# A change to a kernel

A Trainium2 kernel in raw Bass. Each change is traced through the code before it is run; then its result is given, and at the end why.

## The inputs

From the reference program:

~~~python
D_MODEL = 1024
BATCH = 1
SEQ = 512
DEPTH = 1
EPS = 1e-6
GLA_HEADS = 4
GLA_DK = 48
GLA_DV = 96
GLA_GATE_RANK = 16
GLA_GATE_NORM = 16.0
GLA_CHUNK = 64
DSA_HEADS = 6
DSA_DH = 64
IDX_HEADS = 4
IDX_DIM = 32
TOPK_MAX = 256
QUERY_BLOCK = 128
POOL_GROUPS = 4
POOL_GC = 64
POOL_WINDOWS = (2, 4, 8, 16)
REL_BUCKETS = 32
REL_MAX_DIST = 128
GLA_W = GLA_HEADS * GLA_DV
DSA_W = DSA_HEADS * DSA_DH
POOL_W = POOL_GROUPS * POOL_GC
D_MIX = GLA_W + DSA_W + POOL_W
IN_SIZES = (
    GLA_HEADS * GLA_DK,
    GLA_HEADS * GLA_DK,
    GLA_W,
    GLA_GATE_RANK,
    GLA_W,
    DSA_W,
    DSA_W,
    DSA_W,
    DSA_W,
    IDX_HEADS * IDX_DIM,
    IDX_DIM,
    IDX_HEADS,
    POOL_W,
    POOL_W,
)
IN_COLS = sum(IN_SIZES)
CHUNK = 64
D_CONV = D_MODEL
CONV_WIDTH = 31
D_SGU = D_MODEL
SGU_BLOCK = 128
SGU_GROUPS = 8
SGU_GROUP_DIM = D_SGU // SGU_GROUPS
D_IN = 2 * D_CONV + 2 * D_SGU + 2 * D_MODEL
N_EXPERTS = 32
TOP_K = 4
D_EXPERT = D_MODEL
SWIGLU_LIMIT = 7.0
SSD_CONV = 5
def setup_inputs(seed=0):
    out = dict(first_inputs(seed))
    for name, value in second_inputs(seed + 1).items():
        if name != "x":
            out[name + "_2"] = value
    for name, value in third_inputs(seed + 2).items():
        if name != "x":
            out[name + "_3"] = value
    return out
def setup_inputs(seed=0):
    import zlib
    import numpy as np
    out = dict(_drawn_inputs(seed))
    spreads = {}
    factors = {'rel_bias': 3.653,
     'b_in_2': 8.0,
     'conv_b_2': 6.629,
     'ln_a_g_2': 4.221,
     'ln_a_b_2': 8.0,
     'b_a_2': 6.771,
     'ln_v_g_2': 6.066,
     'ln_v_b_2': 8.0,
     'b_s_2': 2.95,
     'b_b_2': 7.835,
     'b_out_2': 2.959,
     'b_router_2': 4.763,
     'b_gu_2': 8.0,
     'b_dn_2': 7.074,
     'norm_mlp_w_3': 7.411,
     'd_skip_3': 64.0,
     'hg_norm_w_3': 21.168,
     'dt_bias_3': 3.712,
     'a_log_3': 3.621,
     'ssd_norm_w_3': 7.639}
    for name, (base, spread) in spreads.items():
        noise = np.random.default_rng([zlib.crc32(name.encode()), seed]).standard_normal(out[name].shape)
        drawn = base * np.exp(spread * noise) if base else spread * noise
        out[name] = __import__('jax').numpy.asarray(drawn.astype(out[name].dtype))
    for name, factor in factors.items():
        out[name] = (out[name] * factor).astype(out[name].dtype)
    return out
~~~

## The kernel

This version passes the check below. Parts that the changes do not touch are left out, as marked.

~~~python
import math
from contextlib import ExitStack
import numpy as np
import concourse.bass as bass
from concourse import mybir
ACT = mybir.ActivationFunctionType
ALU = mybir.AluOpType
AX = mybir.AxisListType.X
F32 = mybir.dt.float32
U32 = mybir.dt.uint32
P = 128
T = 512
D = 1024
KT = D // P
# ... lines 15 to 17 left out
GLA_H, GLA_DK, GLA_DV, GLA_RANK, GLA_CHUNK = 4, 48, 96, 16, 64
DSA_H, DSA_DH, IDX_H, IDX_DIM = 6, 64, 4, 32
# ... lines 20 to 25 left out
HALF = 512
# ... lines 27 to 33 left out
def constant_parts():
    i = np.arange(P)
    row, col = i[:, None], i[None, :]
# ... lines 37 to 62 left out
    at, where = 0, {}
# ... lines 64 to 78 left out
        self.bank = [ctx.enter_context(nc.psum_tensor(f"bank{i}", [P, 512], F32)) for i in range(8)]
        self.stage_n = 0
    def columns(self, name):
        at, n = column_places()[0][name]
        return self.table[:, at:at + n]
    def const(self, name, rows=P):
        at, n = self.where[name]
        return self.consts[0:rows, at:at + n]
def clear_used(nc, used):
# ... lines 88 to 91 left out
            n += 1
        nc.gpsimd.sem_clear(range(used[0], used[0] + n))
        del used[:n]
# ... lines 95 to 101 stand in the diff
    ctx.callback(USED.extend, [s.num for s in out])
    return out
def bufs(nc, ctx, prefix, **shapes):
    out = []
    for name, shape in shapes.items():
        out.append(ctx.enter_context(nc.sbuf_tensor(f"{prefix}_{name}", list(shape), F32)))
    return out
def columns(vector, n=P):
    return vector.rearrange("(t p) -> p t", p=n)
class Stream:
    def __init__(self, core, ctx, name, slots, pieces, side=None, first=None):
# ... lines 113 to 150 left out
class SevenProducts:
    HT = T // 2
    def __init__(self, core, ctx, stream, name, units, places, values, eager=(0,), whole=()):
# ... lines 154 to 156 left out
        self.count = 4 * len(units)
# ... lines 158 to 184 left out
    def split(self, n):
        return sum(m not in self.whole for m in range(n))
    def wait_product(self, engine, n, p):
        at = self.order(n).index(p)
# ... lines 189 to 251 left out
        at = self.split(n)
# ... lines 253 to 297 left out
        at = self.split(n)
# ... lines 299 to 303 left out
        tt = self.nc.vector.tensor_tensor
        (a11, a12), (a21, a22) = self.quadrants(self.weights_of(dve, n), n)
        s1, s2, s3, s4 = (self.S[:, n % 2, i] for i in range(4))
        at = self.split(n)
# ... lines 308 to 316 left out
        tt, at = self.nc.vector.tensor_tensor, 4 * self.sums_of[u]
# ... lines 318 to 339 left out
        tt, part = self.nc.vector.tensor_tensor, self.half_sum[:, n % 2, :]
        other = self.units[n // 4]["into"](2 * n + 1)
        at = self.split(n)
# ... lines 343 to 352 left out
        tt, part = self.nc.vector.tensor_tensor, self.half_sum[:, n % 2, :]
# ... lines 354 to 362 left out
def seven_products(core, ctx, stream, name, units, values, normed=(), places=None):
# ... lines 364 to 428 left out
        self.nc, self.parts, self.ones, self.places, self.bank = nc, parts, ones, places, bank
        self.count = sum(w.shape[1] // HALF for _, w, _ in parts)
# ... lines 431 to 473 left out
    def copy(self, act):
        act.wait_ge(self.turned, self.count)
        at = 0
        for _, w, out in self.parts:
            n = w.shape[1] // P
            self.nc.scalar.copy(out[:, 0:n], self.bank[:, at:at + n]).then_inc(self.copied, 1)
            at += n
def bcast_rows(row, n=P):
# ... lines 482 to 489 left out
    at, where = 0, {}
# ... lines 491 to 504 left out
        loaded, vectors_zeroed, vectors_loaded, turned, copied, ones_set, columns_turned, small = sems(
            nc, ctx, *(f"lx_{s}" for s in ("loaded", "vectors_zeroed", "vectors_loaded", "turned", "copied", "ones",
                                           "columns_turned", "small")))
        block = ctx.enter_context(nc.Block())
        parts = []
        for name, (at, n) in where.items():
# ... lines 511 to 592 left out
    def __init__(self, core, ctx, name, src, dst, ones, scratch, gain, bias=None, centre=False, func=None, eps=EPS,
                 ready=None, rstd=None, banks=(0, 1)):
        nc = core.nc
        self.core, self.src, self.dst, self.ones, self.gain, self.bias = core, src, dst, ones, gain, bias
# ... lines 597 to 620 left out
        nc, ones = self.core.nc, self.ones
# ... lines 622 to 630 left out
        nc, ones = self.core.nc, self.ones
# ... lines 632 to 713 left out
        self.nc, self.x, self.dst, self.ones, self.gain = nc, x, dst, ones, gain
# ... lines 715 to 744 left out
        vec = self.nc.vector
# ... lines 746 to 756 left out
        vec.scalar_tensor_tensor(out=self.rstd[:], in0=self.spread_ps[:], scalar=1.0 / D, in1=self.rstd[:], op0=ALU.mult,
                                 op1=ALU.add).then_inc(self.varied, 1)
# ... lines 759 to 763 left out
        vec = self.nc.vector
# ... lines 765 to 785 left out
        func(self.first, self.first, ACT.Exp, scale=-0.5).then_inc(self.first_inverted, 1)
# ... lines 787 to 824 left out
    B = core.bank
# ... lines 826 to 842 left out
        hidden, wh, wrow, top = bufs(nc, ctx, "sel", hidden=[P, P], wh=[P, TT, IDX_H], wrow=[IDX_H, T], top=[P, 8])
# ... lines 844 to 954 left out
            def after(instruction):
                dve.wait_ge(step, steps.by(instruction))
# ... lines 957 to 1000 left out
    B = core.bank
    CH = T // GLA_CHUNK
    C = GLA_CHUNK
    gq, gk, gv, gz, gate = (to[n] for n in ("gq", "gk", "gv", "gz", "ggate"))
# ... lines 1005 to 1011 left out
        loaded, zeroed, pe_done, act_done, dve_done, chained = sems(
            nc, ctx, "gla_loaded", "gla_zeroed", "gla_product", "gla_scalar", "gla_vector", "gla_state")
# ... lines 1014 to 1154 left out
def dsa_attend(core, to, ident, spare, bias, flip, windows, pick, y, pool_mix):
    nc = core.nc
    B = core.bank
    dq, dk, dv, gate = (to[n] for n in ("dq", "dk", "dv", "dgate"))
    units = [(t, h) for t in range(TT) for h in range(DSA_H)]
    N = len(units)
    with ExitStack() as ctx:
        R = 3
# ... lines 1163 to 1227 left out
            def after(instruction):
                dve.wait_ge(step, steps.by(instruction))
# ... lines 1230 to 1279 left out
class PoolMix:
    def __init__(self, core, ctx, to, pool_w, pool_scale, y):
        nc = core.nc
        self.core, self.u, self.gate, self.y = core, to["pu"], to["pgate"], y
# ... lines 1284 to 1287 left out
        self.loaded, self.step, self.pooled, self.mixed, self.scaled = sems(
            nc, ctx, "pool_loaded", "pool_step", "pool_pooled", "pool_mixed", "pool_scaled")
# ... lines 1290 to 1295 left out
    def sums(self, dve):
# ... lines 1297 to 1299 left out
        def after(instruction):
            dve.wait_ge(self.step, steps.by(instruction))
# ... lines 1302 to 1306 left out
        for k, window in enumerate(WINDOWS):
            tile, row = k // 2, 64 * (k % 2)
# ... lines 1309 to 1335 left out
def mix_out(core, xT, y_gla, y_dsa, y_pool):
    nc = core.nc
    B = core.bank
    parts = [(y_gla, h, GLA_DV) for h in range(4)] + [(y_dsa, k, P) for k in range(3)] + [(y_pool, k, P) for k in range(2)]
    with ExitStack() as ctx:
# ... lines 1341 to 1348 left out
        def _(pe):
            pieces = [stream.take(pe) for _ in range(3)]
            weights = [(w, j) for w in pieces for j in range(w.shape[1])]
# ... lines 1352 to 1390 left out
ALPHA = 2.0 ** 0.25
N_EXPERTS, TOP_K, D_EXPERT = 32, 4, 1024
SWIGLU_LIMIT, SWIGLU_ALPHA = 7.0, 1.702
# ... lines 1394 to 1399 stand in the diff
    B = core.bank
    evict = [evict] * passes if isinstance(evict, tuple) else evict
    with ExitStack() as ctx:
        copied = dict(zip(("scalar", "vector"), sems(nc, ctx, f"{name}_by_scalar", f"{name}_by_vector")))
# ... lines 1404 to 1455 left out
        biased, done = sems(nc, ctx, f"{name}_biased", f"{name}_done")
# ... lines 1457 to 1466 left out
    B = core.bank
# ... lines 1468 to 1471 left out
    bank = lambda n: B[n % 8 if n < SIX else (n - SIX) % 6]
# ... lines 1473 to 1599 left out
    B = core.bank
# ... lines 1601 to 1603 left out
        loaded = core.gating_loaded
# ... lines 1605 to 1691 left out
        (sums,) = bufs(nc, ctx, "ao", sums=[P, 4, T])
# ... lines 1693 to 1701 left out
    B = core.bank
# ... lines 1703 to 1751 left out
def second_block(core, a, xT, hT, ident, ones, early_ctx):
    nc = core.nc
    c = second_columns(core)
    mod = core.mod2
    finish_modulation(core, "mod2", mod, c["b_mod"])
# ... lines 1757 to 1763 stand in the diff
    NE = N_EXPERTS
    SH = [P, TT, NE]
    wr, br, number, upto, part = gate
# ... lines 1767 to 1777 stand in the diff
                                              "chosen", "counted", "expert_known", "listed", "steps_known",
                                              "first_known", "first_picked", "first_out")))
        xb1, xb2 = first_operands(hT)
# ... lines 1781 to 1783 left out
        nth, pos, _, inside, _ = place_tables(hT)
# ... lines 1785 to 1857 left out
        def _(dve):
# ... lines 1859 to 1861 left out
            def after(instruction):
                dve.wait_ge(step, steps.by(instruction))
            tt, wide = nc.vector.tensor_tensor, lambda ap, shape: ap.to_broadcast(shape)
# ... lines 1865 to 1909 left out
            after(nc.vector.tensor_scalar(split[:], n_big[:], float(P), None, ALU.mult))
            after(tt(beyond, met[:, :, 1:2], split[:, 1:2].unsqueeze(1).to_broadcast([P, TT, 1]), ALU.subtract))
            for t in range(TT):
# ... lines 1913 to 1918 stand in the diff
            after(tt(more[:], upto_small[:, NE - 1:NE], upto_big[:, NE - 1:NE], ALU.subtract))
            after(nc.vector.tensor_scalar(passed[:], upto_small[:], 2.0, -2.0, ALU.mult, ALU.add))
            after(tt(passed[:], passed[:], wide(more[:], [P, NE]), ALU.is_le))
            after(tt(passed[:], passed[:], n_small[:], ALU.mult))
            after(nc.vector.memset(passed[:, 0:2], 0.0))
# ... lines 1924 to 1951 stand in the diff
    xb2 = spare[:, 5:7, :].rearrange("p a (k c) -> p (a k) c", c=P)
    return xb1, xb2
def place_tables(spare):
# ... lines 1955 to 1961 stand in the diff
    C = SMALL
    gu, dn, gu_v, dn_v, gu_loaded, dn_loaded = weights
    parts = (slice(0, C), slice(C, 2 * C))
    big_v = rows_dram[0:SMALL_AT + 2 * P, :].rearrange("(b c) d -> b c d", c=P)
# ... lines 1966 to 1972 stand in the diff
        htm = dn[:, 1].rearrange("p (t d) -> p t d", t=TT)
        first_hidT2 = spare[:, 5:7, :].rearrange("p a t -> p (a t)")
        placed = 16 * TT * TOP_K
        hidT1, hidT2, yb1, yb2 = rows1.rearrange("p (j h c) -> p j h c", h=2, c=C), rows2, hid1, hid2
        gu_used = [sems(nc, ctx, *(f"moe_gu_used{x}{q}" for q in range(4))) for x in range(2)]
# ... lines 1978 to 1994 stand in the diff
        def _(sp):
            def load_gu(x, i, quarters=range(4)):
                e = expert_of(sp, x, i + 1)
                for q in quarters:
                    sp.wait_ge(gu_used[x][q], i + 1)
                    sp.dma_start(gu[:, 4 * x + q], gu_v[bass.ds(e, 1), :, 2 * q:2 * q + 2, :].rearrange(
                        "a p k n -> (a p) k n")).then_inc(gu_loaded[x][q], 16)
            def load_dn(x, i, used, parts=range(2)):
                e = expert_of(sp, x, i)
                for c in parts:
                    if used is not None:
                        sp.wait_ge(dn_used[c], used)
                    sp.dma_start(dn[:, c].rearrange("p (k n) -> p k n", n=D), dn_v[
                        bass.ds(e, 1), :, 4 * c:4 * c + 4, :].rearrange("a p k n -> (a p) k n")).then_inc(dn_loaded[c], 16)
# ... lines 2009 to 2015 left out
            last = last_of(sp)
            with sp.Fori(1, last) as i:
                load_gu(0, i)
# ... lines 2019 to 2026 stand in the diff
                pool.wait_ge(rows_known, TT * (j + 1))
                for t in range(TT):
# ... lines 2029 to 2032 left out
        def _(pe):
# ... lines 2034 to 2038 left out
            def turn_rows2(i):
                pe.wait_ge(rows2_loaded, 16 * i)
                turn(rows2, (5, 6), rows2_turned)
            def turn_rows1(i):
                pe.wait_ge(rows1_loaded, 32 * i)
                turn(rows1, (7,), rows1_turned)
            def turn_hid2(i, first):
                pe.wait_ge(hid2_made, 2 * i + 2)
# ... lines 2047 to 2055 stand in the diff
                    pe.wait_ge(xb2_made, 2 * i)
                    pe.wait_ge(read_out, 3 * i)
                for q in range(4):
                    pe.wait_ge(gu_loaded[0][q], 16 * i + 16)
                    for n in range(4):
                        if q == 0 and n == 2 and not first:
                            pe.wait_ge(yb2_made, 2 * i)
                        k = 2 * q + n % 2
                        kk = n % 2
                        for bank, col in (((0, 0), (1, E)), ((2, HALF), (3, E + HALF)))[n // 2]:
                            mm = nc.tensor.matmul(B[bank][:], xb2[:, k, :], gu[:, q, kk, col:col + HALF],
                                                  start=(k == 0), stop=False)
                    if q < 3:
                        mm.then_inc(gu_used[0][q], 1)
                pe.wait_ge(bias2_loaded, 16 * i + 16)
                for r, bank in enumerate((0, 2, 1, 3)):
                    mm = nc.tensor.matmul(B[bank][:], ones[32 * r:32 * r + 1, :], bias[0][32 * r:32 * r + 1, :], start=False,
                                          stop=True)
                mm.then_inc(gu_used[0][3], 1)
            def gate_up1(i, first):
                if not first:
                    pe.wait_ge(xb1_made, i)
                pe.wait_ge(read_out, 3 * i + 1)
                for q in range(4):
                    pe.wait_ge(gu_loaded[1][q], 16 * i + 16)
                    for kk in range(2):
                        k = 2 * q + kk
                        for bank, col in ((0, 0), (1, E)):
                            for h, part in enumerate(parts):
                                mm = nc.tensor.matmul(B[bank][part, :], xb1[:, k % 4, k // 4, :],
                                                      gu[:, 4 + q, kk, col + h * HALF:col + (h + 1) * HALF],
                                                      start=(k == 0), stop=False, skip_group_check=True)
                    if q < 3:
                        mm.then_inc(gu_used[1][q], 1)
                pe.wait_ge(bias1_loaded, 16 * i + 16)
                for r in range(4):
                    mm = nc.tensor.matmul(B[r // 2][parts[r % 2], :], ones[32 * r:32 * r + 1, 0:C],
                                          bias[1][32 * r:32 * r + 1, :], start=False, stop=True, skip_group_check=True)
                mm.then_inc(gu_used[1][3], 1)
            def down2(i, first):
                left = first_hidT2 if first else hidT2
                pe.wait_ge(read_out, 3 * i + 2)
                for c in range(2):
                    pe.wait_ge(dn_loaded[c], 32 * i + 16)
                    pe.wait_ge(hidT2_made, 2 * i + 1 + c)
                    for j in range(4):
                        k = 4 * c + j
                        for n in range(2):
                            mm = nc.tensor.matmul(B[2 + n][:], left[:, k * P:(k + 1) * P],
# ... lines 2105 to 2120 stand in the diff
            def second_half(i, first):
                gate_up1(i, first)
                turn_hid2(i, first)
# ... lines 2124 to 2127 left out
            def step_units(i, first):
                gate_up2(i, False)
                turn_hid1(i)
# ... lines 2131 to 2144 stand in the diff
                act.dma_start(rows2[:], big_v[bass.ds(i, 1), :, :].rearrange("a c n -> (a c) n")).then_inc(
                    rows2_loaded, 16)
            def load_rows1(i):
                for h, part in enumerate(parts):
                    act.dma_start(rows1[part, :], small_v[bass.ds(i, 1), :, h * HALF:(h + 1) * HALF].rearrange(
                        "a c n -> (a c) n")).then_inc(rows1_loaded, 16)
# ... lines 2151 to 2164 left out
            def sigmoid(count, into):
                act.wait_ge(clipped, count)
                nc.scalar.activation(into, g, ACT.Sigmoid, scale=SWIGLU_ALPHA).then_inc(sig_made, 1)
            def hidden2_out(i, first):
                act.wait_ge(hid2_turned, i + 1)
                for c in range(2):
                    nc.scalar.copy((first_hidT2 if first else hidT2)[:, c * HALF:(c + 1) * HALF], B[5 + c][:]).then_inc(hidT2_made, 1)
            def hidden1_out(done):
                act.wait_ge(hid1_turned, done)
                nc.scalar.copy(rows1, B[7][:]).then_inc(hidT1_made, 1)
            def results2_out(i):
                act.wait_ge(dn_used[1], 2 * i + 1)
                for n in range(2):
                    nc.scalar.copy(yb2[:, n * HALF:(n + 1) * HALF], B[2 + n][:]).then_inc(yb2_made, 1)
                act.wait_ge(yb2_made, 2 * i + 2)
                act.dma_start(big_v[bass.ds(i, 1), :, :].rearrange("a c n -> (a c) n"), yb2[:]).then_inc(stored2, 16)
            def results1_out(done):
                act.wait_ge(dn_used[1], 2 * done)
                nc.scalar.copy(yb1, B[4][:]).then_inc(yb1_made, 1)
                act.wait_ge(yb1_made, done)
                for h, part in enumerate(parts):
                    act.dma_start(small_v[bass.ds(done - 1, 1), :, h * HALF:(h + 1) * HALF].rearrange(
                        "a c n -> (a c) n"), yb1[part, :]).then_inc(stored1, 16)
            def step_units(i, first):
# ... lines 2189 to 2206 left out
                act.wait_ge(gu_used[1][3], i + 1)
                load_bias1(e1)
                if first:
                    rows2_out(i + 1)
                results2_out(i)
                load_rows2(i + 2)
# ... lines 2213 to 2231 stand in the diff
            vec = nc.vector
            STEPS = 6
            def hidden(i, third, gate, up, used, hid, made, before):
                def after(instruction, n):
                    instruction.then_inc(step, 1)
                    dve.wait_ge(step, STEPS * i + 2 * third + n)
                if before is not None:
                    dve.wait_ge(*before)
                dve.wait_ge(used, i + 1)
                vec.tensor_scalar(g, gate[:], SWIGLU_LIMIT, None, ALU.min).then_inc(clipped, 1)
                vec.tensor_scalar(u, up[:], SWIGLU_LIMIT, -SWIGLU_LIMIT, ALU.min, ALU.max).then_inc(read_out, 1)
                dve.wait_ge(read_out, 3 * i + third + 1)
                after(vec.tensor_scalar(u, u, 1.0, None, ALU.add), 1)
                dve.wait_ge(sig_made, 3 * i + third + 1)
                after(vec.tensor_tensor(g, g, hid, ALU.mult), 2)
                vec.tensor_tensor(hid, u, g, ALU.mult).then_inc(made, 1)
# ... lines 2248 to 2251 left out
            nth, pos, here, inside, chosen_row = place_tables(spare)
# ... lines 2253 to 2255 left out
            for j in range(TOP_K):
# ... lines 2257 to 2259 left out
                for t in range(TT):
                    vec.tensor_copy(row[TOP_K * t + j][:], chosen_row[:, t, j:j + 1]).then_inc(rows_known, 1)
            for j in range(TOP_K):
# ... lines 2263 to 2272 stand in the diff
    SLOTS = len(core.combine_gathered)
    N = TT * TOP_K
    with ExitStack() as ctx:
        rows, total, bias, shareT = bufs(nc, ctx, "combine", rows=[P, SLOTS, D], total=[P, TT, D],
                                         bias=[N_EXPERTS, D], shareT=[N_EXPERTS, T])
        gathered = core.combine_gathered
        added, used, turned, scaled, loaded, share_turned, share_copied = sems(
            nc, ctx, *(f"combine_{s}" for s in ("added", "used", "turned", "scaled", "loaded", "share_turned", "share_copied")))
# ... lines 2281 to 2309 left out
        def _(pe):
# ... lines 2311 to 2315 left out
            for k in range(KT):
                nc.tensor.matmul(B[k][:], bias[:, k * P:(k + 1) * P], shareT[:], start=True, stop=False,
                                 skip_group_check=True)
# ... lines 2319 to 2324 left out
        def _(act):
            act.wait_ge(share_turned, 1)
            nc.scalar.copy(shareT[:], B[0][0:N_EXPERTS, :]).then_inc(share_copied, 1)
            for k in range(KT):
                nc.scalar.activation(xT[:, k, :], xT[:, k, :], ACT.Copy, scale=ALPHA).then_inc(scaled, 1)
def experts(core, a, xT, hT, ident, ones, mod, c):
    nc = core.nc
    with ExitStack() as s:
# ... lines 2333 to 2339 stand in the diff
            gu, dn = bufs(nc, w, "moe", gu=[P, 8, 2, 2 * D_EXPERT], dn=[P, 2, 4 * D])
            gu_loaded = [sems(nc, w, *(f"moe_gu_loaded{x}{q}" for q in range(4))) for x in range(2)]
            dn_loaded = sems(nc, w, *(f"moe_dn_loaded{q}" for q in range(2)))
            early = w.enter_context(ExitStack())
            gate = bufs(nc, early, "route", wr=[P, KT, N_EXPERTS], br=[P, N_EXPERTS], number=[P, 1], upto=[P, P], part=[P, T])
            (gate_loaded,) = sems(nc, early, "route_loaded")
            weights = (gu, dn, a["w_gu_2"][0].rearrange("e (k p) n -> e p k n", p=P),
                       a["w_dn_2"][0].rearrange("e (k p) n -> e p k n", p=P), gu_loaded, dn_loaded)
            def first_units(sp):
                wr, br, number, upto, _ = gate
# ... lines 2350 to 2353 left out
                sp.dma_start(upto[:], core.const("upto")).then_inc(gate_loaded, 16)
                for x in range(2):
                    for q in range(4):
                        sp.dma_start(gu[:, 4 * x + q], weights[2][x, :, 2 * q:2 * q + 2, :]).then_inc(gu_loaded[x][q], 16)
            scratch = dn[:, 0].rearrange("p (k t) -> p k t", t=T)
            n6 = Norm(core, early, "n6", xT, xT, ones, scratch, c["post1_g"], c["post1_b"], centre=True, eps=LN_EPS,
# ... lines 2360 to 2369 stand in the diff
SSD_ROWS = SSD_BACK + SSD_H
XBC = 1024 + 2 * SSD_G * SSD_N
XT = XBC // P
HG_H = 8
LB_FLOOR = 1e-30
class Steps:
    def __init__(self, core, ctx, dt_bias, a_log, wd_source, ones, ident, rows_dram, columns):
        nc = core.nc
        self.nc, self.B = nc, core.bank
        self.dt_bias, self.a_log, self.wd_source, self.ones, self.ident = dt_bias, a_log, wd_source, ones, ident
        self.rows_dram, self.columns, self.reset_source = rows_dram, columns, core.const("reset128", SSD_ROWS)
        R = SSD_ROWS
        (self.wd, self.reset, self.dt, self.la, self.G, self.V, self.I, self.tmp, self.tmp2, self.neg, self.diag) = bufs(
            nc, ctx, "st", wd=[P, KT, R], reset=[R, T], dt=[R, T], la=[R, T], G=[R, T], V=[R, T], I=[R, T], tmp=[R, T],
            tmp2=[R, T], neg=[R, 1], diag=[R, TT, R])
# ... lines 2385 to 2412 left out
    def turn(self, pe, first, second):
        R = SSD_ROWS
        pe.wait_ge(self.rows_ready, 1)
        for i, (bank, rows) in enumerate(((first, self.dt), (first, self.G), (second, self.V))):
# ... lines 2417 to 2442 left out
        vec, tt = self.nc.vector, self.nc.vector.tensor_tensor
        dt, la, G, V, I, tmp, tmp2 = (x[:] for x in (self.dt, self.la, self.G, self.V, self.I, self.tmp, self.tmp2))
        def after(instruction):
            dve.wait_ge(self.step, steps.by(instruction))
# ... lines 2447 to 2456 left out
        after(vec.scalar_tensor_tensor(out=dt, in0=dt, scalar=0.0, in1=tmp, op0=ALU.max, op1=ALU.add))
# ... lines 2458 to 2468 left out
    def weigh(self, dve):
        vec = self.nc.vector
        dve.wait_ge(self.from_act, 2)
        vec.tensor_tensor(self.V[:], self.V[:], self.dt[:], ALU.mult)
        for c in range(TT):
            last = vec.tensor_scalar(self.diag[:, c, :], self.ident[0:SSD_ROWS, 0:SSD_ROWS], self.tmp2[:, c:c + 1], None,
# ... lines 2475 to 2477 left out
        vec, R = self.nc.vector, SSD_ROWS
        dve.wait_ge(self.turned, 1)
        parts = lambda bank, i: bank[:, i * TT * R:(i + 1) * TT * R].rearrange("p (c h) -> p c h", h=R)
        dT, shift, WT, CD = self.columns
# ... lines 2482 to 2487 left out
    B = core.bank
# ... lines 2489 to 2566 left out
    B = core.bank
# ... lines 2568 to 2599 left out
def ssd_direction(core, d, xbc, x_tm, b_tm, scores, columns, y, rows_dram, hT, zw, z_loaded, z_load, zs):
    nc = core.nc
    B = core.bank
    H = SSD_H
# ... lines 2604 to 2606 left out
    dT, shift, WT, CD = (x[:, :, SSD_BACK * d:SSD_BACK * d + H] for x in columns)
# ... lines 2608 to 2663 left out
            def after(instruction):
                dve.wait_ge(step, steps.by(instruction))
# ... lines 2666 to 2762 left out
    at = KT * P // 2 * d + P // 2 * k
    return rows_dram[at:at + P // 2, :].rearrange("r (two t) -> (r two) t", two=2)
def hgrn_inputs(core, stream, hT, f, q, gate, v_tm, K, total, lower, y_ssd, zs, ssd_gain, ones, kept_dram):
    nc = core.nc
    B = core.bank
# ... lines 2768 to 2770 left out
    with ExitStack() as ctx:
# ... lines 2772 to 2784 left out
        FORGET, BACK, VALUE, QUERY, GATE = range(5)
# ... lines 2786 to 2935 left out
    B = core.bank
# ... lines 2937 to 3180 left out
    B = core.bank
    with ExitStack() as ctx:
        eps_col, sums = bufs(nc, ctx, "hn", eps=[P, 1], sums=[P, 4, T])
        eps_set, squared, summed, logged, inverted, normed, done = sems(
            nc, ctx, *(f"hn_{s}" for s in ("eps", "squared", "summed", "logged", "inverted", "normed", "done")))
# ... lines 3186 to 3287 left out
            def after(instruction):
                dve.wait_ge(step, steps.by(instruction))
# ... lines 3290 to 3468 left out
~~~

## The check

Each version is built for the chip and then run in the instruction-level simulator with its race detector on. The run must end, and the outputs must be finite and agree with the reference within bounds. A version can fail by a data race, a semaphore race, a deadlock, NaN or inf, wrong values, a read of memory that it has not written, or a refusal by the build. The simulator fills memory that was never written with NaN and refuses most reads of bytes that still belong to an earlier tile.

## Change 1, to the kernel above

~~~diff
--- before.py
+++ after.py
@@ -95,7 +95,7 @@
     nc.all_engine_barrier()
 USED = []
 def sems(nc, ctx, *names):
-    if len(USED) > 80:
+    if len(USED) > 80 or USED and len(names) >= 38:
         clear_used(nc, USED)
     out = [ctx.enter_context(nc.semaphore(n)) for n in names]
     assert not {s.num for s in out} & set(USED)
@@ -1394,6 +1394,7 @@
 SMALL = 64
 MAX_STEPS, MIN_STEPS = N_EXPERTS, -(-T * TOP_K // (P + SMALL))
 SMALL_AT = MAX_STEPS * P
+SPILL, SPILL_AT = 32, SMALL_AT + (MAX_STEPS + 1) * SMALL
 N_TABLE = (SMALL_AT + (MAX_STEPS + 2) * SMALL) // P
 def linear(core, stream, name, passes, src, evict, stacked=False, more=None, background=None, normed=()):
     nc = core.nc
@@ -1757,7 +1758,7 @@
     second_mixer(core, a, xT, hT, ident, ones, mod, c)
     early_ctx.close()
     experts(core, a, xT, hT, ident, ones, mod, c)
-def route(core, spare, hT, ident, ones, gate, loaded, rows_dram, row, weight, share, unit_expert, n_steps,
+def route(core, spare, hT, ident, ones, gate, loaded, rows_dram, row, weight, share, unit_expert, last_step,
           normed, loads):
     nc = core.nc
     B = core.bank
@@ -1767,11 +1768,11 @@
     htm = spare.rearrange("p (t d) -> p t d", t=TT)
     with ExitStack() as ctx:
         (fold, lg, top, gt, eq, rank, need, ex, tot, n_e, n_big, n_small, upto_big, upto_small,
-         big_at, small_at, split, passed, more, expert, size) = bufs(
+         big_at, small_at, split, passed, more, expert, size, spill, tail, n_lead, shift, last, tail_expert) = bufs(
             nc, ctx, "route", fold=[P, NE], lg=SH, top=[P, TT, 8], gt=SH, eq=SH,
             rank=SH, need=[P, TT, 1], ex=SH, tot=[P, TT, 1], n_e=[P, NE], n_big=[P, NE], n_small=[P, NE],
             upto_big=[P, NE], upto_small=[P, NE], big_at=[P, NE], small_at=[P, NE], split=[P, NE], passed=[P, NE], more=[P, 1], expert=[P, 2],
-            size=[P, NE])
+            size=[P, NE], spill=[P, NE], tail=[P, NE], n_lead=[P, NE], shift=[P, NE], last=[P, 1], tail_expert=[P, 1])
         (folded, parted, logits, turned, copied, step, shifted, exped, chosen, counted, expert_known, listed,
          steps_known, first_known, first_picked, first_out) = sems(
             nc, ctx, *(f"route_{s}" for s in ("folded", "parted", "logits", "turned", "copied", "step", "shifted", "exped",
@@ -1913,6 +1914,15 @@
                 nc.vector.tensor_scalar(first_rows[:, t, P:], slot[:, 0:SMALL], beyond[:, t, :], None,
                                         ALU.is_equal).then_inc(first_known, 1)
             after(tt(n_small[:], n_e[:], split[:], ALU.is_gt))
+            after(tt(passed[:], n_e[:], split[:], ALU.subtract))
+            after(tt(spill[:], n_small[:], n_big[:], ALU.min))
+            after(nc.vector.scalar_tensor_tensor(out=spill[:], in0=passed[:], scalar=float(SPILL), in1=spill[:],
+                                                 op0=ALU.is_le, op1=ALU.mult))
+            after(nc.vector.memset(spill[:, 0:2], 0.0))
+            after(nc.vector.tensor_tensor_scan(passed[:], ones[:, 0:NE], spill[:], 0.0, ALU.mult, ALU.add))
+            after(nc.vector.scalar_tensor_tensor(out=spill[:], in0=passed[:], scalar=1.0, in1=spill[:],
+                                                 op0=ALU.is_equal, op1=ALU.mult))
+            after(tt(n_small[:], n_small[:], spill[:], ALU.subtract))
             after(nc.vector.memset(n_small[:, 1:2], 1.0))
             after(nc.vector.tensor_tensor_scan(upto_big[:], ones[:, 0:NE], n_big[:], 0.0, ALU.mult, ALU.add))
             after(nc.vector.tensor_tensor_scan(upto_small[:], ones[:, 0:NE], n_small[:], 0.0, ALU.mult, ALU.add))
@@ -1924,28 +1934,54 @@
             after(tt(n_big[:], n_big[:], passed[:], ALU.add))
             after(tt(n_small[:], n_small[:], passed[:], ALU.subtract))
             after(nc.vector.tensor_scalar(split[:], n_big[:], float(P), None, ALU.mult))
-            after(nc.vector.tensor_tensor_scan(upto_big[:], ones[:, 0:NE], n_big[:], 0.0, ALU.mult, ALU.add))
+            after(nc.vector.tensor_scalar(tail[:], n_big[:], 1.0, None, ALU.min))
+            after(nc.vector.memset(tail[:, 0:2], 0.0))
+            after(tt(tail[:], tail[:], spill[:], ALU.add))
+            after(nc.vector.reduce_max(more[:], tail[:], AX))
+            after(tt(tail[:], tail[:], wide(more[:], [P, NE]), ALU.is_equal))
+            after(nc.vector.tensor_tensor_scan(passed[:], ones[:, 0:NE], tail[:], 0.0, ALU.mult, ALU.add))
+            after(nc.vector.scalar_tensor_tensor(out=tail[:], in0=passed[:], scalar=1.0, in1=tail[:],
+                                                 op0=ALU.is_equal, op1=ALU.mult))
+            after(nc.vector.tensor_scalar(passed[:], passed[:], 0.0, None, ALU.is_equal))
+            after(nc.vector.reduce_sum(tail_expert[:], passed[:], AX))
+            after(tt(n_lead[:], n_big[:], tail[:], ALU.subtract))
+            after(nc.vector.tensor_tensor_scan(upto_big[:], ones[:, 0:NE], n_lead[:], 0.0, ALU.mult, ALU.add))
             after(nc.vector.tensor_tensor_scan(upto_small[:], ones[:, 0:NE], n_small[:], 0.0, ALU.mult, ALU.add))
+            after(nc.vector.tensor_scalar(last[:], upto_small[:, NE - 1:NE], -1.0, None, ALU.add))
+            after(tt(last[:], last[:], upto_big[:, NE - 1:NE], ALU.max))
             for x, upto_x in enumerate((upto_big, upto_small)):
                 after(tt(passed[:], upto_x[:], wide(number[:], [P, NE]), ALU.is_le))
                 after(nc.vector.reduce_sum(expert[:, x:x + 1], passed[:], AX))
+            after(tt(tail_expert[:], tail_expert[:], expert[:, 0:1], ALU.subtract))
+            after(tt(more[:], number[:], last[:], ALU.is_equal))
+            after(nc.vector.scalar_tensor_tensor(out=expert[:, 0:1], in0=tail_expert[:], scalar=more[:], in1=expert[:, 0:1],
+                                                 op0=ALU.mult, op1=ALU.add))
             nc.vector.tensor_scalar(expert[:], expert[:], float(NE - 1), None, ALU.min).then_inc(expert_known, 1)
-            nc.vector.tensor_tensor(n_steps[:, 0:1], upto_big[0:1, NE - 1:NE], upto_small[0:1, NE - 1:NE],
-                                    ALU.max).then_inc(steps_known, 1)
-            dve.wait_ge(steps_known, 1)
-            nc.vector.tensor_scalar(n_steps[:, 1:2], n_steps[:, 0:1], 1.0, None, ALU.subtract).then_inc(steps_known, 1)
-            after(tt(big_at[:], upto_big[:], n_big[:], ALU.subtract))
+            nc.vector.tensor_copy(last_step[:, 0:1], last[0:1, :]).then_inc(steps_known, 1)
+            nc.vector.tensor_scalar(last_step[:, 1:2], last[0:1, :], 1.0, None, ALU.subtract).then_inc(steps_known, 1)
+            after(tt(shift[:], wide(last[:], [P, NE]), upto_big[:], ALU.subtract))
+            after(nc.vector.scalar_tensor_tensor(out=shift[:], in0=shift[:], scalar=float(P), in1=tail[:], op0=ALU.mult,
+                                                 op1=ALU.mult))
+            after(tt(big_at[:], upto_big[:], n_lead[:], ALU.subtract))
+            after(nc.vector.tensor_scalar(n_lead[:], n_lead[:], float(P), None, ALU.mult))
             after(nc.vector.tensor_scalar(big_at[:], big_at[:], float(P), -1.0, ALU.mult, ALU.add))
             after(tt(small_at[:], upto_small[:], n_small[:], ALU.subtract))
             after(nc.vector.tensor_scalar(small_at[:], small_at[:], float(SMALL), float(SMALL_AT - 1), ALU.mult, ALU.add))
+            after(nc.vector.tensor_scalar(passed[:], small_at[:], -1.0, float(SPILL_AT - 1), ALU.mult, ALU.add))
+            after(tt(passed[:], passed[:], spill[:], ALU.mult))
+            after(tt(small_at[:], small_at[:], passed[:], ALU.add))
             after(tt(small_at[:], small_at[:], split[:], ALU.subtract))
             after(tt(small_at[:], small_at[:], big_at[:], ALU.subtract))
+            after(tt(small_at[:], small_at[:], shift[:], ALU.subtract))
             for x in range(2):
                 dve.wait_ge(listed, x + 1)
                 nc.vector.tensor_copy(unit_expert[x], B[2 + x][0:1, 0:MAX_STEPS + 1]).then_inc(steps_known, 1)
             after(tt(inside, pos, split[:].unsqueeze(1).to_broadcast(SH), ALU.is_gt))
             after(tt(inside, inside, small_at[:].unsqueeze(1).to_broadcast(SH), ALU.mult))
+            after(tt(gt[:], pos, n_lead[:].unsqueeze(1).to_broadcast(SH), ALU.is_gt))
+            after(tt(gt[:], gt[:], shift[:].unsqueeze(1).to_broadcast(SH), ALU.mult))
             after(tt(pos, pos, big_at[:].unsqueeze(1).to_broadcast(SH), ALU.add))
+            after(tt(pos, pos, gt[:], ALU.add))
             after(tt(pos, pos, inside, ALU.add))
 def first_operands(spare):
     xb1 = spare[:, 3, :].rearrange("p (j h c) -> p j h c", h=2, c=SMALL)
@@ -1955,7 +1991,7 @@
     tables = spare[:, 4, :].rearrange("p (n t e) -> p n t e", n=4, e=N_EXPERTS)
     chosen_row = spare[:, 2, 3 * P:3 * P + TT * TOP_K].rearrange("p (t j) -> p t j", j=TOP_K)
     return (*(tables[:, n] for n in range(4)), chosen_row)
-def expert_blocks(core, weights, spare, ident, ones, b_gu, unit_expert, n_steps, rows_dram, row, weight, share):
+def expert_blocks(core, weights, spare, ident, ones, b_gu, unit_expert, last_step, rows_dram, row, weight, share):
     nc = core.nc
     B = core.bank
     E = D_EXPERT
@@ -1966,7 +2002,13 @@
     small_v = rows_dram[SMALL_AT:, :].rearrange("(b c) d -> b c d", c=C)
     bias_v = b_gu.rearrange("e (r n) -> e r n", r=4)
     with ExitStack() as ctx:
+        QUARTER = D // 4
         rows2, hid2, bias = bufs(nc, ctx, "moe", rows2=[P, D], hid2=[P, D], bias=[P, HALF])
+        quarter = lambda n: slice(SPILL * n, SPILL * (n + 1))
+        by_quarter = lambda ap: ap.rearrange("p (c g r) -> p c g r", g=4, r=SPILL)
+        rows3 = rows2[:, 0:QUARTER]
+        xb3, hid3, hidT3, yb3 = (first_operands(spare)[1][:, 2 * n:2 * n + 2, :].rearrange("p k c -> p (k c)") for n in range(4))
+        late_dn = gu[:, 0:2].rearrange("p c k n -> p c (k n)")
         g, u, hid1, _, rows1 = (spare[:, n, :] for n in range(5))
         xb1, xb2 = first_operands(spare)
         bias = (bias, spare[:, 7, :])
@@ -1978,17 +2020,19 @@
         dn_used = sems(nc, ctx, *(f"moe_dn_used{c}" for c in range(2)))
         (rows2_loaded, rows1_loaded, rows2_turned, rows1_turned, xb2_made, xb1_made, bias2_loaded, bias1_loaded, clipped, read_out, step,
          sig_made, hid2_made, hid1_made, hid2_turned, hid1_turned, hidT2_made, hidT1_made, yb2_made, yb1_made, stored2,
-         stored1, all_in, table_step, rows_known) = sems(
+         stored1, all_in, table_step, rows_known, late_loaded, rows3_loaded, rows3_turned, xb3_made, gated3, clipped3, read_out3,
+         step3, sig3_made, hid3_made, hid3_turned, hidT3_made, down3_done, yb3_made, stored3) = sems(
             nc, ctx, *(f"moe_{s}" for s in (
                 "rows2_loaded", "rows1_loaded", "rows2_turned", "rows1_turned", "xb2_made", "xb1_made", "bias2_loaded", "bias1_loaded",
                 "clipped", "read_out", "step", "sig_made", "hid2_made", "hid1_made", "hid2_turned", "hid1_turned",
                 "hidT2_made", "hidT1_made", "yb2_made", "yb1_made", "stored2", "stored1", "all_in", "table_step",
-                "rows_known")))
+                "rows_known", "late_loaded", "rows3_loaded", "rows3_turned", "xb3_made", "gated3", "clipped3", "read_out3",
+                "step3", "sig3_made", "hid3_made", "hid3_turned", "hidT3_made", "down3_done", "yb3_made", "stored3")))
         block = ctx.enter_context(nc.Block())
-        def count(engine):
-            return engine.value_load(n_steps[0:1, 0:1], min_val=MIN_STEPS, max_val=MAX_STEPS)
         def last_of(engine):
-            return engine.value_load(n_steps[0:1, 1:2], min_val=MIN_STEPS - 1, max_val=MAX_STEPS - 1)
+            return engine.value_load(last_step[0:1, 0:1], min_val=MIN_STEPS - 1, max_val=MAX_STEPS - 1)
+        def before_last(engine):
+            return engine.value_load(last_step[0:1, 1:2], min_val=MIN_STEPS - 2, max_val=MAX_STEPS - 2)
         def expert_of(engine, x, i):
             return engine.value_load(unit_expert[x][0:1, bass.ds(i, 1)], min_val=0, max_val=N_EXPERTS - 1)
         @block.sync
@@ -2019,8 +2063,16 @@
                 load_dn(0, i, 2 * i)
                 load_gu(1, i)
                 load_dn(1, i, 2 * i + 1)
+            sp.wait_ge(rows2_loaded, 16 * last + 16)
+            for g in range(4):
+                sp.dma_start(rows3[quarter(g), :], rows_dram[SPILL_AT:SPILL_AT + SPILL, g * QUARTER:(g + 1) * QUARTER]).then_inc(
+                    rows3_loaded, 16)
             load_dn(0, last, 2 * last)
-            load_dn(1, last, 2 * last + 1)
+            e = expert_of(sp, 1, last)
+            for c in range(2):
+                sp.wait_ge(gu_used[0][c], last + 2)
+                sp.dma_start(late_dn[:, c].rearrange("p (k n) -> p k n", n=D), dn_v[
+                    bass.ds(e, 1), :, 4 * c:4 * c + 4, :].rearrange("a p k n -> (a p) k n")).then_inc(late_loaded, 16)
         @block.gpsimd
         def _(pool):
             for j in range(TOP_K):
@@ -2047,9 +2099,12 @@
                 if not first:
                     pe.wait_ge(xb2_made, 2 * i + 2)
                 turn(hid2, (5, 6), hid2_turned)
-            def turn_hid1(done):
+            def turn_hid1(done, tail=False):
                 pe.wait_ge(hid1_made, done)
-                pe.wait_ge(xb1_made, done)
+                if tail:
+                    pe.wait_ge(read_out3, 1)
+                else:
+                    pe.wait_ge(xb1_made, done)
                 turn(hid1, (7,), hid1_turned)
             def gate_up2(i, first):
                 if not first:
@@ -2105,16 +2160,21 @@
                                                   dn[:, c, j * D + n * HALF:j * D + (n + 1) * HALF], start=(k == 0),
                                                   stop=(k == KT - 1))
                     mm.then_inc(dn_used[c], 1)
-            def down1(done, before):
+            def down1(done, before, tail=False):
                 pe.wait_ge(hidT1_made, done)
                 if before is not None:
                     pe.wait_ge(yb1_made, before)
+                if tail:
+                    pe.wait_ge(late_loaded, 32)
+                    pe.wait_ge(yb3_made, 1)
+                w = late_dn if tail else dn
                 for c in range(2):
-                    pe.wait_ge(dn_loaded[c], 32 * done)
+                    if not tail:
+                        pe.wait_ge(dn_loaded[c], 32 * done)
                     for j in range(4):
                         for h, part in enumerate(parts):
                             mm = nc.tensor.matmul(B[4][part, :], hidT1[:, j, c, :],
-                                                  dn[:, c, j * D + h * HALF:j * D + (h + 1) * HALF],
+                                                  w[:, c, j * D + h * HALF:j * D + (h + 1) * HALF],
                                                   start=(c == 0 and j == 0), stop=(c == 1 and j == 3),
                                                   skip_group_check=True)
                     mm.then_inc(dn_used[c], 1)
@@ -2131,14 +2191,60 @@
                 turn_rows2(i + 1)
                 down1(i, None if first else i - 1)
                 second_half(i, False)
+            def turn3(left, bank, done):
+                for c in range(2):
+                    mm = nc.tensor.transpose(B[bank][:, c * P:(c + 1) * P], left[:, c * P:(c + 1) * P], ident[:])
+                mm.then_inc(done, 1)
+            def gate_up3():
+                left = by_quarter(xb3)
+                pe.wait_ge(xb3_made, 1)
+                for k in range(KT):
+                    for x in range(2):
+                        for g in range(4):
+                            mm = nc.tensor.matmul(B[7][quarter(g), x * QUARTER:(x + 1) * QUARTER], left[:, k % 2, k // 2, :],
+                                                  gu[:, k // 2, k % 2, x * E + g * QUARTER:x * E + (g + 1) * QUARTER],
+                                                  start=(k == 0), stop=False, skip_group_check=True)
+                    if k in (1, 3):
+                        mm.then_inc(gu_used[0][k // 2], 1)
+                for x in range(2):
+                    for g in range(4):
+                        r = 2 * x + g // 2
+                        mm = nc.tensor.matmul(B[7][quarter(g), x * QUARTER:(x + 1) * QUARTER], ones[32 * r:32 * r + 1, 0:SPILL],
+                                              bias[0][32 * r:32 * r + 1, g % 2 * QUARTER:(g % 2 + 1) * QUARTER], start=False,
+                                              stop=True, skip_group_check=True)
+                mm.then_inc(gated3, 1)
+            def down3():
+                left = by_quarter(hidT3)
+                pe.wait_ge(hidT3_made, 1)
+                for k in range(KT):
+                    for g in range(4):
+                        at = k % 4 * D + g * QUARTER
+                        mm = nc.tensor.matmul(B[4][quarter(g), 0:QUARTER], left[:, k % 2, k // 2, :],
+                                              dn[:, k // 4, at:at + QUARTER], start=(k == 0), stop=(k == KT - 1),
+                                              skip_group_check=True)
+                mm.then_inc(down3_done, 1)
             gate_up2(0, True)
             second_half(0, True)
             step_units(1, True)
-            n = count(pe)
-            with pe.Fori(2, n) as i:
+            last = last_of(pe)
+            with pe.Fori(2, last) as i:
                 step_units(i, False)
-            turn_hid1(n)
-            down1(n, last_of(pe))
+            gate_up2(last, False)
+            pe.wait_ge(rows3_loaded, 64)
+            turn3(rows3, 5, rows3_turned)
+            turn_hid1(last)
+            down1(last, before_last(pe))
+            gate_up3()
+            turn_hid2(last, True)
+            down2(last, False)
+            pe.wait_ge(hid3_made, 1)
+            pe.wait_ge(hidT2_made, 2 * last + 2)
+            turn3(hid3, 5, hid3_turned)
+            pe.wait_ge(yb1_made, last)
+            down3()
+            gate_up1(last, False)
+            turn_hid1(last + 1, True)
+            down1(last + 1, None, True)
         @block.scalar
         def _(act):
             def load_rows2(i):
@@ -2213,19 +2319,43 @@
             load_bias2(expert_of(act, 0, 0))
             load_bias1(expert_of(act, 1, 0))
             act.wait_ge(core.rows_placed, placed)
+            def step_tail(i):
+                hidden1_out(i)
+                act.wait_ge(stored2, 16 * i)
+                sigmoid(3 * i + 1, hid2[:, 0:HALF])
+                act.wait_ge(rows3_turned, 1)
+                nc.scalar.copy(xb3, B[5][:, 0:QUARTER]).then_inc(xb3_made, 1)
+                results1_out(i)
+                sigmoid(3 * i + 2, hid2[:, HALF:])
+                act.wait_ge(rows2_loaded, 16 * (i + 1))
+                hidden2_out(i, False)
+                act.wait_ge(clipped3, 1)
+                nc.scalar.activation(hid3, g[:, 0:QUARTER], ACT.Sigmoid, scale=SWIGLU_ALPHA).then_inc(sig3_made, 1)
+                results2_out(i)
+                act.wait_ge(hid3_turned, 1)
+                nc.scalar.copy(hidT3, B[5][:, 0:QUARTER]).then_inc(hidT3_made, 1)
+                act.wait_ge(down3_done, 1)
+                nc.scalar.copy(yb3, B[4][:, 0:QUARTER]).then_inc(yb3_made, 1)
+                act.wait_ge(yb3_made, 1)
+                for n in range(4):
+                    act.dma_start(rows_dram[SPILL_AT:SPILL_AT + SPILL, n * QUARTER:(n + 1) * QUARTER],
+                                  yb3[quarter(n), :]).then_inc(stored3, 16)
+                act.wait_ge(stored1, 32 * i)
+                sigmoid(3 * i + 3, hid1)
+                hidden1_out(i + 1)
             load_rows2(1)
             step_units(0, True)
-            n = count(act)
-            with act.Fori(1, n) as i:
+            last = last_of(act)
+            with act.Fori(1, last) as i:
                 step_units(i, False)
-            hidden1_out(n)
-            results1_out(n)
-            act.wait_ge(stored1, 32 * n)
-            act.wait_ge(stored2, 16 * n)
-            act.wait_ge(rows2_loaded, 16 * (n + 1))
-            act.wait_ge(rows1_loaded, 32 * n)
-            act.wait_ge(bias2_loaded, 16 * n + 16)
-            act.wait_ge(bias1_loaded, 16 * n + 16)
+            step_tail(last)
+            results1_out(last + 1)
+            act.wait_ge(stored1, 32 * last + 32)
+            act.wait_ge(stored2, 16 * last + 16)
+            act.wait_ge(stored3, 64)
+            act.wait_ge(rows1_loaded, 32 * last)
+            act.wait_ge(bias2_loaded, 16 * last + 16)
+            act.wait_ge(bias1_loaded, 16 * last + 16)
             act.sem_inc(all_in, 1)
         @block.vector
         def _(dve):
@@ -2263,10 +2393,29 @@
                 listed(vec.tensor_scalar(here, nth, float(j + 1), None, ALU.is_equal))
                 listed(vec.tensor_tensor(inside, here, share[:], ALU.mult))
                 listed(vec.reduce_sum(weight[:, :, j:j + 1], inside, AX))
+            def hidden3():
+                def after(instruction, n):
+                    instruction.then_inc(step3, 1)
+                    dve.wait_ge(step3, n)
+                gate, up, hid = g[:, 0:QUARTER], u[:, 0:QUARTER], hid3
+                dve.wait_ge(gated3, 1)
+                vec.tensor_scalar(gate, B[7][:, 0:QUARTER], SWIGLU_LIMIT, None, ALU.min).then_inc(clipped3, 1)
+                vec.tensor_scalar(up, B[7][:, QUARTER:2 * QUARTER], SWIGLU_LIMIT, -SWIGLU_LIMIT, ALU.min, ALU.max).then_inc(
+                    read_out3, 1)
+                dve.wait_ge(read_out3, 1)
+                after(vec.tensor_scalar(up, up, 1.0, None, ALU.add), 1)
+                dve.wait_ge(sig3_made, 1)
+                after(vec.tensor_tensor(gate, gate, hid, ALU.mult), 2)
+                vec.tensor_tensor(hid, up, gate, ALU.mult).then_inc(hid3_made, 1)
             step_units(0, True)
-            n = count(dve)
-            with dve.Fori(1, n) as i:
+            last = last_of(dve)
+            with dve.Fori(1, last) as i:
                 step_units(i, False)
+            hidden(last, 0, B[0], B[1], gu_used[0][3], hid2[:, 0:HALF], hid2_made, (hid1_made, last))
+            hidden(last, 1, B[2], B[3], gu_used[0][3], hid2[:, HALF:], hid2_made, (hid2_made, 2 * last + 1))
+            dve.wait_ge(hid2_made, 2 * last + 2)
+            hidden3()
+            hidden(last, 2, B[0], B[1], gu_used[1][3], hid1, hid1_made, (hid3_made, 1))
 def combine(core, rows_dram, row, weight, share, ident, b_dn, gain, xT):
     nc = core.nc
     B = core.bank
@@ -2333,7 +2482,7 @@
         weight, share = bufs(nc, s, "ex", weight=[P, TT, TOP_K], share=[P, TT, N_EXPERTS])
         lists = s.enter_context(nc.sbuf_tensor("ex_lists", [1, 2 * MAX_STEPS + 4], mybir.dt.int32))
         unit_expert = [lists[:, x * (MAX_STEPS + 1):(x + 1) * (MAX_STEPS + 1)] for x in range(2)]
-        n_steps = lists[:, 2 * MAX_STEPS + 2:]
+        last_step = lists[:, 2 * MAX_STEPS + 2:]
         row = [s.enter_context(nc.sbuf_tensor(f"ex_row{n}", [P, 1], mybir.dt.uint32)) for n in range(TT * TOP_K)]
         rows_dram = a["y_dram"]
         with ExitStack() as w:
@@ -2360,10 +2509,10 @@
                       rstd=gate[-1])
             n7 = Norm(core, early, "n7", xT, hT, ones, scratch, mod[:, 32:40], mod[:, 24:32], centre=True, eps=LN_EPS,
                       ready=n6)
-            route(core, dn[:, 1], hT, ident, ones, gate, gate_loaded, rows_dram, row, weight, share, unit_expert, n_steps,
+            route(core, dn[:, 1], hT, ident, ones, gate, gate_loaded, rows_dram, row, weight, share, unit_expert, last_step,
                   (n6, n7), first_units)
             early.close()
-            expert_blocks(core, weights, hT, ident, ones, a["b_gu_2"][0], unit_expert, n_steps, rows_dram, row, weight, share)
+            expert_blocks(core, weights, hT, ident, ones, a["b_gu_2"][0], unit_expert, last_step, rows_dram, row, weight, share)
         combine(core, rows_dram, row, weight, share, ident, a["b_dn_2"][0], mod[:, 40:48], xT)
 SSD_H, SSD_DH, SSD_N, SSD_G, SSD_CONV = 16, 64, 128, 2, 5
 SSD_BACK = 32
~~~

### Trace

1. The hunks, in order.
- `sems`: also clears when 38 or more names are asked at once.
- `SPILL=32`, `SPILL_AT = 4096 + 33*64 = 6208`.
- `route`: `n_steps` becomes `last_step`; small buffers `spill, tail, n_lead, shift, last, tail_expert`.
- DVE routing: picks one spill expert and one tail expert, writes `last`, shifts row places, reuses `gt`.
- `expert_blocks`: views `rows3` (in `rows2`), `xb3, hid3, hidT3, yb3` (in `xb2`), `late_dn` (in `gu[:, 0:2]`); 15 new semaphores; `last_of`, `before_last`.
- SP: loads `rows3` and `late_dn`.
- PE: `tail` flags, `turn3` (B[5]), `gate_up3` (B[7]), `down3` (B[4]), an unrolled last step.
- ACT: `step_tail`, new final waits.
- DVE: `hidden3`, unrolled last step.
- `experts`: renames.

2. Semaphores and space. The list has 25 + 15 = 40 names, so 40 ≥ 38 triggers `clear_used`, which ends in `nc.all_engine_barrier()`. It clears only numbers already released into `USED`. SBUF grows by four [P,32] and two [P,1] fp32 buffers in `route`, about 520 bytes a partition; the new expert buffers are views.

3. Bounds. `SPILL_AT + SPILL = 6240`, and the table holds `N_TABLE = (4096 + 34*64)//128 = 49` blocks, 6272 rows. Small units end at 4096 + 33*64 = 6208 at most, so the spill rows lie apart. `last_step` has `68 - 66 = 2` columns, both written, with two increments of `steps_known` as before. `more[:]` is [P,1], a legal pointer scalar.

4. The meaning of `last`. Formerly `n = max(big, small)` and steps ran 0..n-1. Now `last = max(upto_small - 1, upto_big of n_lead)`, and steps run 0..last. `n_lead` drops the tail unit, which `shift` places at block `last`. With 16 big and 16 small units, `n_lead` sums to 15 and `last = 15`: loops cover 2..14 on PE, and step 15 is unrolled. The counts agree.

5. Is `rows2` free when SP writes `rows3`? SP waits `rows2_loaded >= 16*last + 16`. `load_rows2(1)` and `load_rows2(i + 2)` for i = 0..last-1 give last + 1 loads, so 16·(last+1) is the final count. The last read of `rows2` as rows is `turn_rows2(last)` in PE step last-1. The opening line of `load_rows2` is left out. As `hidT2`, `rows2` was read by `down2(last-1)`, which `results2_out` awaits through `dn_used[1]` before `load_rows2(last+1)`. That load therefore closes it.

6. `rows3` against `hidden2_out(last, False)`, which rewrites `rows2`. ACT passes `act.wait_ge(rows3_turned, 1)` earlier in `step_tail`, so the transposes have read it. Closed.

7. B[5] in `turn3(rows3, 5, …)`. The earlier readers are `rows2_out(last)`, covered by `pe.wait_ge(xb2_made, 2 * i)` in `gate_up2(last)`, and `hidden2_out(last-1)`, covered in `down2(last-1)`. The later writer `turn_hid2(last, True)` follows `pe.wait_ge(xb3_made, 1)`. The second `turn3` waits `hidT2_made >= 2*last + 2`. Ordered on each side.

8. `xb3` overwrites `xb2[:, 0:2]`, read by `gate_up2(last)`. ACT copies after `sigmoid(3*i + 1)`, whose `clipped` follows `dve.wait_ge(gu_used[0][3], last + 1)`. That increment sits on the last matmul of `gate_up2`. The Trainium skill, "PSUM — Partial Sum Buffer", states that matmuls start and complete in program order, so the reads are done. `hid3`, `hidT3` and `yb3` come later still.

9. B[7] before `gate_up3`. `turn_hid1(last)` writes it, `hidden1_out(last)` reads it, and `down1` waits `hidT1_made >= last` before `gate_up3` is issued. The next writer, `turn_hid1(last + 1, True)`, waits `read_out3`. Both sides have their wait.

10. `late_dn`. `gu_used[0][0]` and `[0][1]` stand at last + 1 after `gate_up2(last)`. `gate_up3` adds one each at k = 1 and k = 3, after its last reads of `gu[:, 0]` and `gu[:, 1]`. SP waits `last + 2`, and PE waits `late_loaded >= 32`, the full count. `dn_loaded[c]` reaches `32*last + 16` through `load_dn(0, last, …)`, as `down2(last)` needs.

11. Accumulation inside `gate_up3`. Does each group keep its k = 0 product? The output is `B[7][quarter(g), x * QUARTER:(x + 1) * QUARTER]` with `QUARTER = 256`. So x = 0 is columns 0..255 and x = 1 is columns 256..511 of one 2 KiB bank, on the same 32 partitions for a given g. The flag is `start=(k == 0)`, true for both x. By hand for g = 0:
- k = 0, x = 0: start clears the bits of bank 7, quadrant 0, writes columns 0..255, sets their bits.
- k = 0, x = 1: start clears the same zero region again, writes columns 256..511. The bits of 0..255 are now clear.
- k = 1, x = 0: no start and clear bits, so the product overwrites the k = 0 partial sum.
- k = 2..7 and the bias matmul add onto it.

The same page states that a starting matmul clears the written-bits over the whole bank on the quadrants it writes, and that the start of a second open group there makes the first group's next matmul overwrite, with no error. `skip_group_check=True` is set on these matmuls. In `gate_up1` the groups differ by bank (0, 1) or by partition halves, which is why that code is sound. Here the gate half of the spill rows lacks the contribution of features 0..127 in all four quadrants. The up half is right. The result is finite and wrong.

12. `down3` has one group per quadrant of B[4], columns 0..255, so its starts do not meet. It waits `yb1_made >= last`, and `down1(last + 1, None, True)` waits `yb3_made`. No fault there.

13. Do the wrong rows reach the output? `small_at` moves to `SPILL_AT - 1` for the expert with `spill = 1`. That needs an expert numbered 2 or higher with a big unit and a remainder of 1..32 rows. With 512·4 = 2048 rows over 32 experts and an enlarged `b_router_2`, loads are uneven, so such an expert is plausible but depends on the data. The lines that set `n_big` are left out. If one exists, `combine` gathers its spill rows with their weights.

14. Are unplaced spill rows read? SP loads all 32 rows at `SPILL_AT`, and only the remainder is scattered there. The big and small units are padded likewise; what fills `y_dram` beforehand is left out. Padded rows become separate output partitions and are never gathered, so the printed lines show no spread into placed rows.

15. The bias matmuls of `gate_up3` go r = 0, 0, 1, 1, 2, 2, 3, 3 from different row tiles into B[7]. Each quadrant g gets two: r = g//2 and r = 2 + g//2, four instructions apart. The Trainium skill, "PSUM — Partial Sum Buffer", warns that different row tiles must not write one bank and quadrant at once. No wait separates them. This is a possible conflict that rests on timing within one queue.

16. Deadlock. `turn_hid2(last)` needs `hid2_made = 2*last + 2`, which needs the second sigmoid. ACT reaches it after `results1_out(last)`, met by `down1(last)`. `hidden2_out` precedes the `clipped3` wait, and `gated3` is already given. `gate_up1(last)` needs `read_out >= 3*last + 1` and precedes the third `hidden`. `dn_used[1]` reaches `2*last + 2` at the late `down1`. No cycle appears.

17. Weighing. The lost k = 0 product of step 11 occurs on every schedule, and the simulator follows the written-bits. It ranks above the possible row-tile conflict of step 15 and the open question of step 14. It shows only if a spill expert exists and the error on those few rows exceeds the bounds; an eighth of the gate contraction missing makes that likely. The forecast is a run that ends with finite, wrong values.

Verdict before the run: it gives wrong values (chance of passing: 12 in 100).

### Result

The version failed with a data race.

~~~text
PsumBankConflict: PSUM bank conflict (core 0): PE WRITE(bank7) and the earlier PE WRITE(bank7) both use PSUM bank 7, partitions 0-31, and nothing orders them: the earlier instruction is PE instruction #3904 and engine PE is only synchronized with PE instructions through #3823. PSUM collision: two Tensor Engine matmuls from different row tiles (stationary operands at SBUF partitions 0 and 64, tiling mode 32x32) write the same PSUM bank quadrant (partitions 0-31 and 0-31) without ordering. The PE array runs different row tiles of one tiling mode concurrently; on trn2 this is NRT error 1004 (PSUM_COLLISION) at 4 or more fp32 columns per matmul and silently wrong sums at 1-2 columns.
Prior Instruction I-7704 :  PE Matmult out=[dt.float32@bank7_set:[[512, 32], [1, 256]]] in=[dt.float32@moe_bias_set:[[512, 1], [1, 256]], dt.float32@all_ones_set:[[128, 1], [1, 32]]] start_tensor_calc=False stop_tensor_calc=True tile_size=(32, 32) tile_position=(0, 0) 
Current Instruction I-7708 :  PE Matmult out=[dt.float32@bank7_set+256:[[512, 32], [1, 256]]] in=[dt.float32@moe_bias_set+32768:[[512, 1], [1, 256]], dt.float32@all_ones_set+8192:[[128, 1], [1, 32]]] start_tensor_calc=False stop_tensor_calc=True tile_size=(32, 32) tile_position=(64, 0) 
~~~

## Why change 1 failed

Another version passed the same check. Against the failing version:

~~~diff
--- before.py
+++ after.py
@@ -2102,7 +2102,7 @@
             def turn_hid1(done, tail=False):
                 pe.wait_ge(hid1_made, done)
                 if tail:
-                    pe.wait_ge(read_out3, 1)
+                    pe.wait_ge(clipped3, 1)
                 else:
                     pe.wait_ge(xb1_made, done)
                 turn(hid1, (7,), hid1_turned)
@@ -2201,7 +2201,7 @@
                 for k in range(KT):
                     for x in range(2):
                         for g in range(4):
-                            mm = nc.tensor.matmul(B[7][quarter(g), x * QUARTER:(x + 1) * QUARTER], left[:, k % 2, k // 2, :],
+                            mm = nc.tensor.matmul(B[(7, 1)[x]][quarter(g), 0:QUARTER], left[:, k % 2, k // 2, :],
                                                   gu[:, k // 2, k % 2, x * E + g * QUARTER:x * E + (g + 1) * QUARTER],
                                                   start=(k == 0), stop=False, skip_group_check=True)
                     if k in (1, 3):
@@ -2209,7 +2209,7 @@
                 for x in range(2):
                     for g in range(4):
                         r = 2 * x + g // 2
-                        mm = nc.tensor.matmul(B[7][quarter(g), x * QUARTER:(x + 1) * QUARTER], ones[32 * r:32 * r + 1, 0:SPILL],
+                        mm = nc.tensor.matmul(B[(7, 1)[x]][quarter(g), 0:QUARTER], ones[32 * r:32 * r + 1, 0:SPILL],
                                               bias[0][32 * r:32 * r + 1, g % 2 * QUARTER:(g % 2 + 1) * QUARTER], start=False,
                                               stop=True, skip_group_check=True)
                 mm.then_inc(gated3, 1)
@@ -2234,6 +2234,7 @@
             turn3(rows3, 5, rows3_turned)
             turn_hid1(last)
             down1(last, before_last(pe))
+            pe.wait_ge(read_out, 3 * last + 1)
             gate_up3()
             turn_hid2(last, True)
             down2(last, False)
@@ -2242,6 +2243,7 @@
             turn3(hid3, 5, hid3_turned)
             pe.wait_ge(yb1_made, last)
             down3()
+            pe.wait_ge(read_out3, 1)
             gate_up1(last, False)
             turn_hid1(last + 1, True)
             down1(last + 1, None, True)
@@ -2400,7 +2402,7 @@
                 gate, up, hid = g[:, 0:QUARTER], u[:, 0:QUARTER], hid3
                 dve.wait_ge(gated3, 1)
                 vec.tensor_scalar(gate, B[7][:, 0:QUARTER], SWIGLU_LIMIT, None, ALU.min).then_inc(clipped3, 1)
-                vec.tensor_scalar(up, B[7][:, QUARTER:2 * QUARTER], SWIGLU_LIMIT, -SWIGLU_LIMIT, ALU.min, ALU.max).then_inc(
+                vec.tensor_scalar(up, B[1][:, 0:QUARTER], SWIGLU_LIMIT, -SWIGLU_LIMIT, ALU.min, ALU.max).then_inc(
                     read_out3, 1)
                 dve.wait_ge(read_out3, 1)
                 after(vec.tensor_scalar(up, up, 1.0, None, ALU.add), 1)
~~~

The bias loop of the new `gate_up3` writes `B[7][quarter(g), x * QUARTER:(x + 1) * QUARTER]` from `ones[32 * r:32 * r + 1, 0:SPILL]` with `r = 2 * x + g // 2`. For g = 0, x = 0 gives r = 0: I-7704, tile (0, 0). Four matmuls later x = 1 gives r = 2: I-7708, tile (64, 0), its bias offset 32768 = 64 × 512. Both write bank 7, partitions 0-31, with no wait between them.

The rule comes from the message and from the Trainium skill, "PSUM — Partial Sum Buffer": different row tiles of one tiling mode run concurrently, so two of them must not write one bank and quadrant unsynchronized. That page measures error 1004 from 4 fp32 columns up; these write 256, so an overlap would harm a chip (not run).

The repair's `B[(7, 1)[x]][quarter(g), 0:QUARTER]` leaves one bias matmul per bank and quadrant, the vector read follows to `B[1]`, and the waits on `read_out` and `read_out3` guard that bank. This cures the reported pair. In `gate_up2` and `gate_up1` each r already had its own bank or partition half.

The message counts by quadrant, while the vendor guide quoted on that page says the whole bank. The repair keeps r = 0 and 1 in bank 7 on different quadrants; the pass does not settle that for the chip.

The trace in hindsight. Step 15 found the pair, and its r values and distance of four agree with the message. It then closed with "a possible conflict that rests on timing within one queue", and step 17 ranked it below step 11. The unchecked assumption was that the fault appears only if the two matmuls happen to overlap. The race detector reports any such pair that nothing orders, and step 15 had itself written "No wait separates them". The report was thus certain on every schedule, independent of the data, and due during the run, while wrong values are compared only after the run ends.

Step 11 stands by the written-bit rule: two `start=(k == 0)` groups shared a bank and quadrant. Its effect on the output is not run. The passing version does not have it, since x = 1 moved to `B[1]`. The counts of the other steps hold on recount. Step 5 is wrong that the opening line of `load_rows2` is left out: its `def` ends a hunk of the diff, and its whole body, the `act.dma_start(rows2[:], …)` with no wait, is printed in the kernel. The ordering that step 5 draws from `results2_out` is unaffected.

To carry over. When matmuls whose stationary operands start at different 32-partition offsets are added, list bank and quadrant for each output; two row tiles of one tiling mode on one bank and quadrant with no wait or explicit drain between them conflict, even at disjoint columns and in program order. Such an unordered pair stops the checked run before any wrong value is compared, so it ranks first.
